# Forward pass of modulated transformer layers with attention, delta-rule and mixing blocks

A Trainium2 kernel in Tile, and a series of changes to it. Each change is traced through the code, then its result is given.

`PLAN` lists every weight unit in the order of its use, and `pump` loads the units ahead of use by DMA from the sync queue into the raw pools. A matrix unit is split on the scalar and vector engines into high and low `F32R` parts, and `mm3` or `mmt` accumulates three tensor-engine products in PSUM. A modulation unit is reduced against one condition vector, or two for `w_mod_2`, by `mod_unit`, one column at a time, and the eighth column of a chunk triggers the bias add. `get` and `flush` walk the plan in program order, so a chunk is complete only for instructions traced after its eighth unit. Tile orders reads, writes and slot reuse of each tile, and the phases open and close pools one after another.

## The inputs

The reference program's inputs, by name, type and shape:

~~~text
x: float32 [1, 256, 1024]
c: float32 [1, 1024]
positions: int32 [1, 256]
ada_w: float32 [2, 1024, 6144]
ada_b: float32 [2, 6144]
norm_mix_g: float32 [2, 1024]
norm_ffn_g: float32 [2, 1024]
attn_w_in: float32 [1, 1024, 3072]
attn_w_out: float32 [1, 1024, 1024]
gdn_w_in: float32 [1, 1024, 4112]
gdn_conv_w: float32 [1, 4, 3072]
gdn_a_log: float32 [1, 8]
gdn_dt_bias: float32 [1, 8]
gdn_norm_g: float32 [1, 128]
gdn_w_out: float32 [1, 1024, 1024]
ffn_w_in: float32 [2, 1024, 5632]
ffn_w_out: float32 [2, 2816, 1024]
final_norm_g: float32 [1024]
c_2: float32 [1, 1024]
ctx_2: float32 [1, 256, 1024]
c_ctx_2: float32 [1024]
w_mod_2: float32 [2, 1024, 9216]
b_mod_2: float32 [2, 9216]
ffn1_norm_2: float32 [2, 1024]
ffn1_w_in_2: float32 [2, 1024, 5632]
ffn1_w_out_2: float32 [2, 2816, 1024]
mix_norm_2: float32 [2, 1024]
w_in_2: float32 [2, 1024, 1696]
conv_w_2: float32 [2, 3, 256]
q_norm_2: float32 [2, 384]
w_uq_2: float32 [2, 384, 768]
kv_norm_2: float32 [2, 256]
w_ukv_2: float32 [2, 256, 1024]
w_out_2: float32 [2, 1024, 1024]
ffn2_norm_2: float32 [2, 1024]
ffn2_w_in_2: float32 [2, 1024, 5632]
ffn2_w_out_2: float32 [2, 2816, 1024]
final_norm_2: float32 [1024]
~~~

## The kernel

This version passes the check below. Parts that the changes do not touch are left out, as marked.

~~~python
import math
from contextlib import ExitStack
import numpy as np
import concourse.bass as bass
import concourse.tile as tile
from concourse import mybir
F32 = mybir.dt.float32
F32R = mybir.dt.float32r
I32 = mybir.dt.int32
AF = mybir.ActivationFunctionType
OP = mybir.AluOpType
AX = mybir.AxisListType
T = 256
D = 1024
KT = D // 128
FT = 2816 // 128
EPS = 1e-6
MODS_IN, MODS_OUT = 10, 10
THIRDS = [(0, 8), (8, 15), (15, 22)]
UNIT = 1024
NEG = -1.0e30
LOG_SET = "natural_log_exp_and_others"
SILU_SET = "silu_and_others"
ATTN_SCALE = 96.0 ** -0.5
def _mods(name, l, ch):
    return [("mod", (name, l, ch, m), [(name + "_t", l, ch * 1024 + m * 128, 0, 1024)]) for m in range(KT)]
def _cols(key, name, l, c0, w=128, kts=KT):
    return ("mat", key, [(name, l, kt * 128, c0, w) for kt in range(kts)])
def _rows(key, name, l, m, k0, k1):
    return ("mat", key, [(name, l, k * 128, m * 128, 128) for k in range(k0, k1)])
def _evenly(units, mods, a, b):
    n = len(units) - a - b
    out, k = [], 0
    for i, u in enumerate(units):
        out.append(u)
        while k < len(mods) and i >= a + k * n // len(mods):
            out.append(mods[k])
            k += 1
    return out
def _ffn_units(key, win, wout, l):
    u = []
    for t, (j0, j1) in enumerate(THIRDS):
        for j in range(j0, j1):
            u.append(_cols((key, "g", j), win, l, j * 128))
            u.append(_cols((key, "u", j), win, l, 2816 + j * 128))
        for m in range(KT):
            u.append(_rows((key, "o", t, m), wout, l, m, j0, j1))
    return u
def _mix_units(l):
    w = "w_in_2"
    u = [_cols(("kv", l, j), w, l, 1408 + j * 128) for j in range(2)]
    u.append(_cols(("kr", l), "w_kr", l, 0))
    u += [_cols(("ql", l, j), w, l, 1024 + j * 128) for j in range(3)]
    for n, o in (("f", 0), ("cc", 512), ("cx", 768), ("cb", 256)):
        u += [_cols((n, l, j), w, l, o + j * 128) for j in range(2)]
    u.append(("mat", ("uk", l), [("w_ukn", l, kt * 128, n * 128, 128) for n in range(4) for kt in range(2)]))
    u.append(("mat", ("ur", l), [("w_uqr", l, kt * 128, r * 128, 128) for r in range(2) for kt in range(3)]))
    for i in range(2):
        u.append(("mat", ("un", l, i), [("w_uqn", l, kt * 128, (2 * i + j) * 128, 128)
                                        for j in range(2) for kt in range(3)]))
        if i == 0:
            u.append(("mat", ("uv", l), [("w_ukv_v", l, kt * 128, 0, 512) for kt in range(2)]))
    u += [_rows(("mo", l, m), "w_out_2", l, m, 0, 8) for m in range(8)]
    return u
def plan():
    def A(l, *chs):
        return sum([_mods("ada_w", l, c) for c in chs], [])
    def B(l, *chs):
        return sum([_mods("w_mod_2", l, c) for c in chs], [])
    u = A(0, 1, 0)
    a = "attn_w_in"
    q = []
    for s, base in (("a", 0), ("b", 1536)):
        for m in range(4):
            q.append(_cols(("q" + s, m), a, 0, base + m * 128))
            q.append(_cols(("k" + s, m), a, 0, base + 512 + m * 128))
        for h in range(4):
            q.append(("mat", ("v" + s, h), [(a, 0, (2 * h + i) * 128, base + 1024, 512) for i in range(2)]))
    for s in range(2):
        for m in range(0, 8, 2):
            q.append(("mat", ("ao", s, m), [("attn_w_out", 0, (4 * s + k) * 128, (m + i) * 128, 128)
                                            for i in range(2) for k in range(4)]))
    u += _evenly(q, A(0, 2, 3, 4, 5), 4, 0)
    u += _evenly(_ffn_units(("f", 0), "ffn_w_in", "ffn_w_out", 0), A(1, 0, 1, 2), MODS_IN, MODS_OUT)
    g = "gdn_w_in"
    q = [("mat", ("ab",), [("gdn_ab", None, kt * 128, 0, 128) for kt in range(KT)])]
    for h in range(8):
        q += [_cols((s, h), g, 0, i * 1024 + h * 128) for i, s in enumerate("qkv")]
    q += [_cols(("z", h), g, 0, 3072 + h * 128) for h in range(8)]
    q += [_rows(("go", s, m), "gdn_w_out", 0, m, 4 * s, 4 * s + 4) for s in range(2) for m in range(8)]
    u += _evenly(q, A(1, 3, 4, 5), 0, 4)
    u += _evenly(_ffn_units(("f", 1), "ffn_w_in", "ffn_w_out", 1), B(0, 1, 0), MODS_IN, 2 * MODS_OUT)
    u += _evenly(_ffn_units(("f1", 0), "ffn1_w_in_2", "ffn1_w_out_2", 0), B(0, 2, 3, 4, 5, 6, 7, 8), 5, MODS_OUT)
    u += _mix_units(0)
    u += _evenly(_ffn_units(("f2", 0), "ffn2_w_in_2", "ffn2_w_out_2", 0), B(1, 0, 1, 2, 3), MODS_IN, MODS_OUT)
    u += _evenly(_ffn_units(("f1", 1), "ffn1_w_in_2", "ffn1_w_out_2", 1), B(1, 4, 5, 6, 7, 8), MODS_IN, MODS_OUT)
    u += _mix_units(1)
    u += _ffn_units(("f2", 1), "ffn2_w_in_2", "ffn2_w_out_2", 1)
    return u
PLAN = plan()
WIDTH = [sum(b[4] for b in x[2]) for x in PLAN]
OFFS = np.concatenate([[0], np.cumsum([w * 128 for w in WIDTH])]).tolist()
WTOTAL = OFFS[-1]
def pack_weights(inp):
    arr = dict(inp)
    g = inp["gdn_w_in"][0]
    ab = np.zeros((D, 128), np.float32)
    ab[:, 0:8] = g[:, 4096:4104]
    ab[:, 32:40] = g[:, 4104:4112]
    arr["gdn_ab"] = ab
    for n in ("ada_w", "w_mod_2"):
        arr[n + "_t"] = inp[n].transpose(0, 2, 1)
    arr["w_kr"] = np.tile(inp["w_in_2"][:, :, 1664:1696], (1, 1, 4))
    ukv = inp["w_ukv_2"].reshape(2, 256, 8, 128)
    arr["w_ukn"] = ukv[:, :, :, :64].reshape(2, 256, 512)
    arr["w_ukv_v"] = ukv[:, :, :, 64:].reshape(2, 256, 512)
    uq = inp["w_uq_2"].reshape(2, 384, 8, 96)
    arr["w_uqn"] = uq[:, :, :, :64].reshape(2, 384, 512)
    arr["w_uqr"] = uq[:, :, :, 64:].reshape(2, 384, 256)
    out = np.empty(WTOTAL, np.float32)
    for (kind, key, blocks), w, o in zip(PLAN, WIDTH, OFFS):
        v = out[o:o + 128 * w].reshape(128, w)
        c = 0
        for name, l, r0, c0, cw in blocks:
            a = arr[name] if l is None else arr[name][l]
            v[:, c:c + cw] = a[r0:r0 + 128, c0:c0 + cw]
            c += cw
    return out
def _vec(v):
    return np.ascontiguousarray(v.reshape(-1, 128).T)
COLS = {}
def _col_plan():
    o = 0
# ... lines 134 to 141 left out
NCOL = _col_plan()
def pack_cols(i):
    def pad(v):
        p = np.zeros((128, 1), np.float32)
        p[:v.size, 0] = v
        return p
    def lay(v):
        return np.concatenate([_vec(v[l]) for l in range(v.shape[0])], axis=1)
# ... lines 150 to 163 left out
def constants():
    c = {}
    p = np.arange(128)
    c["ident"] = np.eye(128)
    c["ones"] = np.ones((128, 128))
    c["triu"] = (p[:, None] <= p[None, :]) * 1.0
    c["tril"] = (p[:, None] >= p[None, :]) * 1.0
# ... lines 171 to 202 left out
    c["rot2"] = r2.T
    n = np.arange(256)
    an = 2 * np.pi * ((n[:, None] * n[None, :]) % 256) / 256.0
    cn = np.stack([np.cos(an), -np.sin(an)], 0).reshape(2, 2, 128, 256).transpose(2, 1, 0, 3)
    c["dft_n"] = cn.reshape(128, 1024)
    d = np.arange(64)
    ad = 2 * np.pi * ((d[:, None] * d[None, :]) % 64) / 64.0
    dd = np.zeros((128, 256))
    for g in range(2):
        s = slice(64 * g, 64 * g + 64)
        dd[s, 64 * g:64 * g + 64] = np.cos(ad) / 128.0
        dd[s, 128 + 64 * g:128 + 64 * g + 64] = np.sin(ad) / 128.0
    c["dft_d"] = dd
    f = np.float32
    row, col = (n // 64).astype(f), (n % 64).astype(f)
    inv = f(1.0) / (f(10000.0) ** (np.arange(0, 16, 2, dtype=f) / f(16.0)))
    ang = np.stack([row[:, None] * inv, col[:, None] * inv], 1).astype(f)
    ang = ang[:, np.array([0, 0, 1, 1]), :].reshape(256, 32).T
    c["rope2"] = np.concatenate([np.tile(np.cos(ang), (4, 1)), np.tile(np.sin(ang), (4, 1))], 1)
    return {k: np.ascontiguousarray(v.astype(np.float32)) for k, v in c.items()}
CONST = constants()
CONST_GROUPS = (("ident", "ones", "triu", "half", "rot1"),
                ("tril", "trimid", "upper", "m_causal", "m_sb", "m_lev"),
                ("rot2", "dft_n", "dft_d", "rope2"))
class Unit:
    def __init__(self, hi, lo):
        self.hi, self.lo = hi, lo
PHASES = {
    "attn": {"h": (512, 8), "qz": (512, 6), "v": (512, 4), "u": (256, 4), "og": (512, 8), "pz": (768, 3),
             "sm": (512, 2), "e": (768, 1), "pt": (768, 1), "tab": (512, 1), "t": (256, 2)},
    "ffn1": {"hb": (KT * 520, 1), "t": (256, 2), "s": (256, 4), "hid": (512, 11), "cnd": (1024, 2), "junk": (1024, 1)},
    "ffn2": {"h": (512, 16), "t": (256, 4), "s": (512, 2), "hid": (512, 18), "cnd": (1024, 2), "junk": (1024, 1)},
    "gdn": {"h": (512, 8), "t": (256, 2), "qk": (512, 5), "v": (256, 5), "at": (384, 4), "lt": (384, 4),
            "vb": (256, 4), "dec": (384, 2), "kb": (256, 1), "m": (512, 2), "dt": (512, 3), "d": (512, 2),
            "y": (512, 2), "uu": (512, 2), "os": (512, 4)},
    "mix": {"h": (512, 18), "t": (256, 2), "raw": (512, 6), "tmp": (512, 5), "o": (512, 8), "pt": (512, 4), "ru": (256, 1)},
}
LEAD = 2
FIRST = 2 * KT
AHEAD = 2
TAIL = 3
class Builder:
    RAW, RAWM, SPL = 6, 2, 5
    LOOK, LOOKS = 12, 3
    def __init__(self, tc, es, a):
        self.tc, self.nc, self.a = tc, tc.nc, a
        def pool(name, bufs=1, **k):
            return es.enter_context(tc.tile_pool(name=name, bufs=bufs, **k))
        self.cp = pool("const")
        self.xp = pool("x")
        self.rp = pool("raw", self.RAW)
        self.rm = pool("rawm", self.RAWM)
        self.sp = pool("spl", self.SPL)
        self.np_ = pool("norm")
        self.sm = pool("small", 8)
        self.pp = pool("psum", space=bass.MemoryType.PSUM)
        self.pos = self.pd = self.ps = 0
        self.raw, self.spl = {}, {}
        self.mod = {}
        self.nt = 0
        self.pes = None
        self.early = {}
        self.table_set, self.table_load, self.table_users = None, None, []
    def phase(self, name):
        if self.pes is not None:
            self.pes.close()
        self.pes = ExitStack()
        if name:
            self.tags = PHASES[name]
            self.wp = self.pes.enter_context(self.tc.tile_pool(name=name, bufs=1, reuse_waits="tile"))
    def named(self, tag):
        self.nt += 1
        return f"{tag}_{self.nt}"
    def t(self, tag, n=None, dt=F32):
        pool, (c, b) = (self.ep, self.early[tag]) if tag in self.early else (self.wp, self.tags[tag])
        return pool.tile([128, n or c], dt, name=self.named(tag), tag=tag, bufs=b)
    def col(self, n):
        return self.sm.tile([128, n], F32, name=self.named("s"), tag="s")
    def keep(self, n, name):
        return self.cp.tile([128, n], F32, name=name)
    def nrm(self, tag, n, bufs):
        return self.np_.tile([128, n], F32, name=self.named(tag), tag=tag, bufs=bufs)
    def psum(self, tag, bufs):
        return self.pp.tile([128, 512], F32, name=self.named("p" + tag), tag=tag, bufs=bufs)
    def mm(self):
        return self.psum("mm", 3)
    def ax(self):
        return self.psum("ax", 4)
    def pump(self):
        nc = self.nc
        while self.pd < min(len(PLAN), self.pos + self.LOOK):
            kind, n, i = PLAN[self.pd][0], WIDTH[self.pd], self.pd
            p, tag = (self.rp, "raw") if kind == "mat" or i < FIRST and i % 3 else (self.rm, "rawm")
            t = p.tile([128, UNIT], F32, name=f"r{i}", tag=tag)
            nc.sync.dma_start(t[:, :n], self.a["w"][OFFS[i]:OFFS[i] + 128 * n].rearrange("(p c) -> p c", p=128))
            self.raw[i] = t
            self.pd += 1
        ahead, i = 0, self.pos
        while i < self.pd and ahead < self.LOOKS:
            if PLAN[i][0] == "mat":
                ahead += 1
                if i >= self.ps:
                    n = WIDTH[i]
                    r = self.raw.pop(i)
                    h = self.sp.tile([128, UNIT], F32R, name=f"h{i}", tag="wh")
                    lo = self.sp.tile([128, UNIT], F32R, name=f"l{i}", tag="wl")
                    nc.scalar.copy(h[:, :n], r[:, :n])
                    nc.vector.tensor_tensor(lo[:, :n], r[:, :n], h[:, :n].bitcast(F32), op=OP.subtract)
                    self.spl[i] = Unit(h, lo)
                    self.ps = i + 1
            i += 1
    def get(self, key):
        self.flush()
        i = self.pos
        assert PLAN[i][1] == key, (PLAN[i][1], key)
        self.pump()
        self.pos += 1
        return self.spl.pop(i)
    def flush(self, n=len(PLAN)):
        end = self.pos + n
        while self.pos < min(end, len(PLAN)) and PLAN[self.pos][0] != "mat":
            self.pump()
            r = self.raw.pop(self.pos)
            self.mod_unit(PLAN[self.pos][1], r)
            self.pos += 1
    def mm3(self, out, u, j, ah, al, start, stop, w=128):
        nc = self.nc
        wh, wl = u.hi[:, j * w:j * w + w], u.lo[:, j * w:j * w + w]
        nc.tensor.matmul(out, wh, ah, start=start, stop=False)
        nc.tensor.matmul(out, wh, al, start=False, stop=False)
        nc.tensor.matmul(out, wl, ah, start=False, stop=stop)
    def mmt(self, out, ah, al, u, j, start, stop, w=512):
        nc = self.nc
        wh, wl = u.hi[:, j * w:j * w + w], u.lo[:, j * w:j * w + w]
        nc.tensor.matmul(out, ah, wh, start=start, stop=False)
        nc.tensor.matmul(out, ah, wl, start=False, stop=False)
        nc.tensor.matmul(out, al, wh, start=False, stop=stop)
    def gemm(self, u, h, c0, c1, p=None):
        p = self.mm()[:, :c1 - c0] if p is None else p
        k = len(h)
        for j, (ah, al) in enumerate(h):
            self.mm3(p, u, j, ah[:, c0:c1], al[:, c0:c1], j == 0, j == k - 1)
        return p
    def lead(self, units, h, c0, c1):
        ps = [(self.ax if i % 2 else self.mm)()[:, :c1 - c0] for i in range(len(units))]
        k = len(h)
        for j, (ah, al) in enumerate(h):
            for u, p in zip(units, ps):
                self.mm3(p, u, j, ah[:, c0:c1], al[:, c0:c1], j == 0, j == k - 1)
        return ps
    def pair(self, tag, n):
        if n <= T:
            t = self.t(tag, 512, F32R)
            return t[:, :n], t[:, T:T + n]
        return self.t(tag, 512, F32R)[:, :n], self.t(tag, 512, F32R)[:, :n]
    def split(self, src, hi, lo):
        self.nc.scalar.copy(hi, src)
        self.nc.vector.tensor_tensor(lo, src, hi.bitcast(F32), op=OP.subtract)
        return hi, lo
    def table(self, name):
        if name == self.table_set:
            return
        p = self.nc.scalar.preload_act_table_set(name)
        for i in self.table_users:
            self.after(p, i)
        self.table_set, self.table_load, self.table_users = name, p, []
    def after(self, i, j):
        self.tc.add_manual_dep(i.ins, j.ins.name, mybir.DependencyInfo(
            mybir.DependencyClass.NoSync, mybir.DependencyReason.DATA), reason="table order")
    def act(self, out, src, func, **k):
        self.table(LOG_SET if func in (AF.Exp, AF.Ln) else SILU_SET)
        i = self.nc.scalar.activation(out, src, func, **k)
        self.after(i, self.table_load)
        self.table_users.append(i)
    def condition(self, n, t):
        src = self.a["cond"][n:n + 1, :]
        self.nc.scalar.dma_start(t, bass.AP(tensor=src.tensor, offset=src.offset, ap=[[0, 128], [1, D]]))
        self.act(t, t, AF.Silu)
        return t
    def conditions(self):
        self.conds[1:] = [self.condition(n, self.t("cnd")) for n in (1, 2)]
    def mod_unit(self, key, r):
        nc = self.nc
        name, l, ch, m = key
        ns = 1 if name == "ada_w" else 2
        if m == 0:
            self.mod[name, l, ch] = self.keep(8 * ns, f"mod_{name}_{l}_{ch}")
        t = self.mod[name, l, ch]
        for s in range(ns):
            o = self.t("junk") if s < ns - 1 else r
            nc.vector.scalar_tensor_tensor(o, r, 1.0, self.conds[ns - 1 + s], op0=OP.mult, op1=OP.mult,
                                           accum_out=t[:, 8 * s + m:8 * s + m + 1])
        if m == KT - 1:
            o, _ = COLS["ada_b" if ns == 1 else "b_mod_2"]
            nch = 6 if ns == 1 else 9
            b = self.cols[:, o + (l * nch + ch) * 8:o + (l * nch + ch) * 8 + 8]
            for s in range(ns):
                v = t[:, 8 * s:8 * s + 8]
                nc.vector.tensor_tensor(v, v, b, op=OP.add)
                if ns == 2 and ch in (2, 8):
                    nc.vector.tensor_scalar(v, v, 0.5, None, op0=OP.mult)
    def gain(self, name, l, gname, ch):
        t = self.mod[name, l, ch]
        o = COLS[gname][0] + 8 * l
        ns = 1 if name == "ada_w" else 2
        r = self.keep(8 * ns, f"gain_{name}_{l}_{ch}")
        for s in range(ns):
            self.nc.vector.scalar_tensor_tensor(r[:, 8 * s:8 * s + 8], t[:, 8 * s:8 * s + 8], 1.0,
                                                self.cols[:, o:o + 8], op0=OP.add, op1=OP.mult)
        return r
    def rsq(self, ss, inv, eps=EPS):
        nc = self.nc
        r, y, a = self.nrm("r", T, 3), self.nrm("y", T, 2), self.nrm("a", T, 2)
        self.act(y, ss, AF.Ln, scale=inv, bias=self.eps[eps])
        self.act(y, y, AF.Exp, scale=-0.5)
        nc.scalar.activation(r, y, AF.Copy, scale=-0.5 * inv)
        nc.vector.tensor_tensor(a, y, y, op=OP.mult)
        nc.vector.scalar_tensor_tensor(a, ss, eps / inv, a, op0=OP.add, op1=OP.mult)
        nc.vector.scalar_tensor_tensor(r, a, -3.0 / inv, r, op0=OP.add, op1=OP.mult)
        return r
    def stats(self, total=KT, gains=None):
        return {"gains": gains, "acc": None, "first": {}, "n": {}, "total": total, "p": {}}
    def push(self, st, src, c0, c1):
# ... lines 426 to 443 left out
        if n == tot:
            for g in range(c0 // T, c1 // T):
                p = st["p"][g] = (self.ax() if g else self.psum("nm", 1))[:, :T]
                cg = slice(g * T, g * T + T)
                if tot > 1:
                    a = st["acc"] if tot > 2 else st["first"][g]
                    nc.tensor.matmul(p, self.ones, a[:, cg], start=True, stop=False)
                nc.tensor.matmul(p, self.ones, s[:, cg], start=tot == 1, stop=True)
    def enter(self, st, ns, A, B, lead):
        if callable(st):
# ... lines 454 to 480 left out
    def resid(self, m, p, c0, c1, gate):
        for s in range(c0 // T, c1 // T):
            v = self.x[m][:, s * T:s * T + T]
            self.nc.vector.scalar_tensor_tensor(v, p[:, s * T - c0:s * T + T - c0],
                                                gate[:, 8 * s + m:8 * s + m + 1], v, op0=OP.mult, op1=OP.add)
    def project_out(self, units, src, ns, gate, st, tail=True):
        n = ns * T
        lead = KT - TAIL if ns > 1 and tail else KT
        ps = self.lead([self.get(units(m)) for m in range(3)], src, 0, n) if ns == 1 else []
        for m in range(lead):
# ... lines 491 to 494 left out
        if lead < KT:
            us = [self.get(units(m)) for m in range(lead, KT)]
            for s in range(ns):
                for m in range(lead, KT):
                    p = self.gemm(us[m - lead], src, s * T, s * T + T)
                    self.resid(m, p, s * T, s * T + T, gate())
                    self.push(st, self.x[m], s * T, s * T + T)
    def ffn(self, key, st, ns, A, B, gate, more, before_last=None, conds=True):
        nc = self.nc
        n = ns * T
        hid, us = {}, {}
        def act_raw(j, pg, pu):
            g, s, b = self.t("s"), self.t("s"), self.col(2)
            for i, (p, v) in enumerate(((pg, g), (pu, s))):
                nc.scalar.copy(b[:, i:i + 1], p[:, T:T + 1])
                nc.vector.tensor_tensor(v, p[:, :T], r, op=OP.mult)
            self.act(g, g, AF.Silu, bias=b[:, 0:1])
            nc.vector.scalar_tensor_tensor(s, s, b[:, 1:2], g, op0=OP.add, op1=OP.mult)
            hid[j] = self.split(s, *self.pair("hid", T))
        def act(j, pg, pu, c0, c1):
            if ns == 1:
                return act_raw(j, pg, pu)
            s = self.t("s")
            self.act(s[:, :c1 - c0], pg, AF.Silu)
            nc.vector.tensor_tensor(s[:, :c1 - c0], s[:, :c1 - c0], pu, op=OP.mult)
            if j not in hid:
                hid[j] = self.pair("hid", n)
            self.split(s[:, :c1 - c0], hid[j][0][:, c0:c1], hid[j][1][:, c0:c1])
# ... lines 523 to 535 left out
        else:
            h = self.enter(st, ns, A, B, lead)
        if conds:
            self.conditions()
        new = self.stats(gains=more) if more is not False else None
# ... lines 541 to 552 left out
    def rope_tables(self):
        nc = self.nc
        pi = self.t("u", dt=I32)
        nc.scalar.dma_start(pi, bass.AP(tensor=self.a["pos"].tensor, offset=self.a["pos"].offset,
                                        ap=[[0, 128], [1, T]]))
        ang, kk, rr = self.t("u"), self.t("u"), self.t("u")
        nc.vector.tensor_copy(kk, pi)
        o = COLS["inv_freq"][0]
        nc.vector.tensor_scalar(ang, kk, self.cols[:, o:o + 1], None, op0=OP.mult)
        tab = self.t("tab")
        magic = 12582912.0
        c1, c2 = 6.28125, 0.0019350051879882812
        c3 = 2 * math.pi - c1 - c2
        for i, (sh, add) in enumerate(((0.25, math.pi / 2), (0.0, 0.0))):
            nc.vector.tensor_scalar(kk, ang, 1 / (2 * math.pi), sh, op0=OP.mult, op1=OP.add)
            nc.vector.tensor_scalar(kk, kk, magic, None, op0=OP.add)
            nc.vector.tensor_scalar(kk, kk, magic, None, op0=OP.subtract)
            nc.vector.scalar_tensor_tensor(rr, kk, -c1, ang, op0=OP.mult, op1=OP.add)
            nc.vector.scalar_tensor_tensor(rr, kk, -c2, rr, op0=OP.mult, op1=OP.add)
            nc.vector.scalar_tensor_tensor(rr, kk, -c3, rr, op0=OP.mult, op1=OP.add)
            if add:
                nc.vector.tensor_scalar(rr, rr, add, None, op0=OP.add)
            nc.vector.tensor_scalar(rr, rr, math.pi, -math.pi, op0=OP.min, op1=OP.max)
            self.act(tab[:, i * T:i * T + T], rr, AF.Sin)
        return tab[:, :T], tab[:, T:]
# ... lines 578 to 593 left out
    def headsplit(self, src):
        z = self.t("qz")
        self.nc.scalar.activation(z[:, :T], src, AF.Copy, scale=self.c0["half"][:, 0:1])
        self.nc.vector.tensor_scalar(z[:, T:], src, self.c0["half"][:, 1:2], None, op0=OP.mult)
        return z
# ... lines 599 to 642 left out
    def moba_scores(self, qkv, hp):
        nc = self.nc
        qz, ks, v = qkv
        P = self.t("pz").rearrange("p (a k) -> p a k", a=2)
# ... lines 647 to 692 left out
    def sb_weights(self, z, e):
        nc = self.nc
        tl = self.c["tril"]
        for a in range(2):
            c = self.ax()
            nc.tensor.matmul(c[:, 0:128], tl, e[:, a, 0:128], start=True, stop=True)
            nc.tensor.matmul(c[:, 128:256], tl, e[:, a, 128:256], start=True, stop=False)
            nc.tensor.matmul(c[:, 128:256], self.ones, e[:, a, 256:384], start=False, stop=True)
            nc.tensor.matmul(c[:, 256:384], tl, e[:, a, 256:384], start=True, stop=True)
            nc.vector.tensor_tensor(z[:, a], z[:, a], c[:, :384], op=OP.subtract)
        self.act(z, z, AF.Exp)
    def scale(self, st, A):
        r = self.rsq(st["p"][0], 1.0 / D)
        for k, x in enumerate(self.x):
            self.nc.vector.scalar_tensor_tensor(x[:, T:], x[:, :T], A[:, k:k + 1], r, op0=OP.mult, op1=OP.mult)
    def shift(self, B):
        h = [self.pair("h", T) for _ in range(KT)]
        for k, (hi, lo) in enumerate(h):
            t, b = self.x[k][:, T:], B[:, k:k + 1]
            self.nc.scalar.activation(hi, t, AF.Identity, bias=b)
            self.nc.vector.scalar_tensor_tensor(lo, t, b, hi.bitcast(F32), op0=OP.add, op1=OP.subtract)
        return h
    def attention(self, B, gate):
        h = self.shift(B)
        qa = self.moba_proj(h)
        P, oa, ob, ze = {}, [], [], {}
        for i in range(5):
            if i < 4:
                P[i] = self.moba_scores(qa, i)
            if i > 0:
                oa.append(self.moba_values(qa, i - 1, P[i - 1]))
        qb = self.sb_proj(h)
        for i in range(6):
            if i < 4:
                ze[i] = self.sb_scores(qb, i)
            if 0 < i < 5:
                self.sb_weights(*ze[i - 1])
            if i > 1:
                ob.append(self.av(ze[i - 2][0], qb[2], i - 2))
        new = self.stats()
        for s, o in ((0, oa), (1, ob)):
            for m in range(0, 8, 2):
                u = self.get(("ao", s, m))
                for i in range(2):
                    p = self.mm()[:, :T]
                    for j in range(4):
                        self.mm3(p, u, 4 * i + j, o[j][0], o[j][1], j == 0, j == 3)
                    self.resid(m + i, p, 0, T, gate())
                    if s:
                        self.push(new, self.x[m + i], 0, T)
        return new
    def gdn_gates(self, h):
# ... lines 745 to 747 left out
        dt, al = COLS["dt"][0], COLS["a_log"][0]
        na = self.keep(1, "neg_a")
        self.act(na, self.cols[:, al:al + 1], AF.Exp)
        nc.vector.tensor_scalar(na, na, -1.0, None, op0=OP.mult)
# ... lines 752 to 762 left out
        for tt in range(2):
            nc.tensor.transpose(q[:, 64 * tt:64 * tt + 64], g[0:64, 128 * tt:128 * tt + 128], self.ident[0:64, 0:64])
        gb = self.keep(128, "gb")
        nc.scalar.copy(gb, q[:, :128])
        self.gb = gb
        c = self.ax()
        for tt in range(2):
            nc.tensor.matmul(c[:, 8 * tt:8 * tt + 8], self.c["trimid"], gb[:, 64 * tt:64 * tt + 8],
                             start=True, stop=True)
        self.gc = self.keep(16, "gc")
        nc.vector.tensor_copy(self.gc, c[:, :16])
    def conv4(self, y, p, i):
        nc = self.nc
        o = COLS["gdn_conv"][0] + 4 * i
        w = [self.cols[:, o + j:o + j + 1] for j in range(4)]
        nc.scalar.activation(y, p, AF.Copy, scale=w[3])
        for sft in (1, 2, 3):
            nc.vector.scalar_tensor_tensor(y[:, sft:], p[:, :T - sft], w[3 - sft], y[:, sft:],
                                           op0=OP.mult, op1=OP.add)
# ... lines 782 to 793 left out
    def gdn_norm(self, qkv):
        nc = self.nc
        for qk, v in qkv:
            st = self.stats(1)
            self.push(st, qk, 0, 512)
            rq, rk = self.rsq(st["p"][0], 1.0), self.rsq(st["p"][1], 1.0)
            nc.vector.scalar_tensor_tensor(qk[:, :T], qk[:, :T], 128.0 ** -0.5, rq, op0=OP.mult, op1=OP.mult)
            nc.vector.tensor_tensor(qk[:, T:], qk[:, T:], rk, op=OP.mult)
    def bcol(self, i):
        return self.gb[:, i:i + 1].to_broadcast([128, 128])
# ... lines 804 to 839 left out
    def gdn_inverse(self, lts, dt):
        nc = self.nc
        lev = self.c["m_lev"]
        def masked(n, pair):
            m = self.t("m")
            mv = m.rearrange("p (h b t) -> p h b t", h=2, b=2)
            for a in range(2):
                nc.gpsimd.tensor_tensor(mv[:, a], pair[a].rearrange("p (b t) -> p b t", b=3)[:, 0::2, :],
                                        lev[:, None, n * 128:n * 128 + 128].to_broadcast([128, 2, 128]), op=OP.mult)
            return m
        def tr(src):
            p = self.ax()
            for i in range(4):
                nc.tensor.transpose(p[:, i * 128:i * 128 + 128], src[:, i * 128:i * 128 + 128], self.ident)
            t = self.t("d")
            nc.scalar.copy(t, p)
            return t
        def prod(a, b):
            p = self.ax()
            for i in range(4):
                s = slice(i * 128, i * 128 + 128)
                nc.tensor.matmul(p[:, s], a[:, s], b[:, s], start=True, stop=True)
            return p
        G = range(len(lts))
# ... lines 864 to 889 left out
    def gdn_read(self, mats, dt):
        nc = self.nc
        G = range(len(mats) // 2)
# ... lines 893 to 938 left out
        def zs():
            for hd in range(8):
                p = self.gemm(self.get(("z", hd)), h, 0, T)
                nc.scalar.copy(self.x[hd][:, T:], p)
                yield
        def gated(s):
            for hd, o in enumerate(os[s]):
                nc.gpsimd.tensor_tensor(o, o, self.x[4 * s + hd][:, T:], op=OP.mult)
            return [self.split(o, *self.pair("h", T)) for o in os[s]]
        def out(s, og):
            for m in range(KT):
                p = self.gemm(self.get(("go", s, m)), og, 0, T)
                self.resid(m, p, 0, T, gate())
                if s:
                    self.push(new, self.x[m], 0, T)
        def invert(mats):
            dt = {}
            return self.gdn_inverse([[mats[2 * g + a][1] for a in range(2)] for g in range(2)], dt), dt
        def together(*steps):
            steps = list(steps)
            while steps:
                for s in list(steps):
                    if next(s, steps) is steps:
                        steps.remove(s)
# ... lines 963 to 986 left out
    def mix(self, l, st, A, B, gate, ns):
        nc, c = self.nc, self.c
        no = T * ns
        raw, us = {}, {}
        first = (("kv", l, 0), ("kv", l, 1), ("kr", l), ("ql", l, 0))
        def put(key, p, c0, c1):
            if key not in raw:
                raw[key] = self.t("raw")
            nc.scalar.copy(raw[key][:, c0:c1], p)
        def lead(h, s):
            if s == 0:
                for key in first:
                    us[key] = self.get(key)
            keys = [key for key in first if key[0] != "ql" or s < ns]
            cc = (s * T, s * T + T)
            for key, p in zip(keys, self.lead([us[key] for key in keys], h, *cc)):
# ... lines 1003 to 1015 left out
        for j in (1, 2):
            put(("ql", l, j), self.gemm(self.get(("ql", l, j)), h, 0, no), 0, no)
        kv = [raw["kv", l, j] for j in range(2)]
        ql = [raw["ql", l, j] for j in range(3)]
        kr = raw["kr", l]
        normed(kv, "kv_norm_2", 512)
        normed(ql, "q_norm_2", no)
# ... lines 1023 to 1027 left out
        K = []
# ... lines 1029 to 1043 left out
        V = []
# ... lines 1045 to 1058 left out
    def fourier(self, l, h, ns):
# ... lines 1060 to 1068 left out
        for s in range(ns):
            P = []
# ... lines 1071 to 1122 left out
    def latent(self, u, j, ql, no):
        ps = self.mm()
        for kt in range(3):
            self.mm3(ps[:, :no], u, 3 * j + kt, ql[kt][0], ql[kt][1], kt == 0, kt == 2)
        return ps[:, :no]
    def rotated(self, l, ql, no):
        u = self.get(("ur", l))
        out = []
        for r in range(2):
            q = self.t("raw")
            self.nc.scalar.copy(q[:, :no], self.latent(u, r, ql, no))
            out.append(q)
# ... lines 1135 to 1137 left out
    def queries(self, l, p, ql, qr, no):
# ... lines 1139 to 1141 left out
        ps = self.latent(self.un, p % 2, ql, no)
        a, b = self.t("raw"), self.t("raw")
        r, j = qr[p // 2], 64 * (p % 2)
        nc.gpsimd.memset(b[32:64, :no], 0.0)
# ... lines 1146 to 1150 left out
    def weights(self, q, k):
        s = self.mm()[:, :k.shape[-1]]
        self.nc.tensor.matmul(s, q, k, start=True, stop=True)
        P = self.t("tmp")[:, :k.shape[-1]]
        self.softmax_rows(s[:, None, :], 1, ATTN_SCALE, P[:, None, :])
        return P
    def turned(self, P):
        n = P.shape[-1]
        p = self.ax()[:, :n]
        for b in range(n // 128):
            self.nc.tensor.transpose(p[:, 128 * b:128 * b + 128], P[:, 128 * b:128 * b + 128], self.ident)
        pt = self.t("pt")[:, :n]
        self.nc.scalar.copy(pt, p)
        return pt
    def attend(self, queries, K, V, ns, out):
        nc = self.nc
        Q = {0: queries(0)}
        blocks = [(p, s, qt) for p in range(4) for s in range(ns) for qt in range(2)]
        P, o = {}, None
        for i in range(len(blocks) + AHEAD):
            pts = [self.turned(w) for w in P.pop(i - AHEAD)] if i >= AHEAD else None
            if i < len(blocks):
                p, s, qt = blocks[i]
                q0, k0 = s * T + 128 * qt, s * T
                P[i] = [self.weights(Q[p][a][:, q0:q0 + 128], K[2 * p + a][:, k0:]) for a in range(2)]
                if i % (2 * ns) == 2 * ns - 2 and p < 3:
                    Q[p + 1] = queries(p + 1)
            if pts:
                p, s, qt = blocks[i - AHEAD]
                if qt == 0:
                    o = self.psum("nm", 1)
                nb = 4 - 2 * s
                for b in range(nb):
                    for a in range(2):
                        h = slice(128 * p + 64 * a, 128 * p + 64 * a + 64)
                        nc.tensor.matmul(o[64 * a:64 * a + 64, 128 * qt:128 * qt + 128], V[2 * s + b][:, h],
                                         pts[a][:, 128 * b:128 * b + 128], start=b == 0, stop=b == nb - 1)
                if qt == 1:
                    nc.scalar.copy(out[p][:, s * T:s * T + T], o[:, :T])
    def load_consts(self, i, tag):
        names = CONST_GROUPS[i]
        n = sum(CONST[x].shape[1] for x in names)
        t = self.cp.tile([128, n], F32, name=f"const{i}", tag=tag)
        self.nc.sync.dma_start(t, self.a[f"const{i}"])
        o, c = 0, {}
        for x in names:
            c[x] = t[:, o:o + CONST[x].shape[1]]
            o += CONST[x].shape[1]
        return c
    def scaled(self, r, gname):
        o = COLS[gname][0]
        for k in range(KT):
            v = self.x[k][:, :T]
            self.nc.vector.scalar_tensor_tensor(v, v, self.cols[:, o + k:o + k + 1], r, op0=OP.mult, op1=OP.mult)
            yield k, v
    def build(self):
        nc, a = self.nc, self.a
        self.cols = self.keep(NCOL, "cols")
        nc.sync.dma_start(self.cols, a["cols"])
        self.conds = [self.condition(0, self.keep(D, "cond")), None, None]
        self.phase("attn")
        self.rope = self.rope_tables()
        g0 = self.load_consts(0, "cst0")
        self.c0 = g0
        self.ident, self.ones, self.triu = g0["ident"], g0["ones"], g0["triu"]
        self.pump()
        self.x = []
        for k in range(KT):
            t = self.xp.tile([128, 512], F32, name=f"x{k}")
            nc.scalar.dma_start(t[:, :T], a["xT"][:, k])
            self.x.append(t)
        self.eps = {}
        for e in (EPS, EPS * EPS):
            self.eps[e] = self.keep(1, f"eps{e}")
            nc.vector.memset(self.eps[e], e)
        self.table(LOG_SET)
        st = self.stats()
        for k in range(KT):
            self.push(st, self.x[k], 0, T)
        def mods(name, l, i, gname):
            self.flush()
            return self.gain(name, l, gname, i + 1), self.mod[name, l, i], lambda: self.mod[name, l, i + 2]
        first = {}
        def context():
            new = self.stats()
            for k in range(KT):
                nc.scalar.dma_start(self.x[k][:, T:], a["ctxT"][:, k])
                self.push(new, self.x[k], T, 512)
            self.early = {"h": (512, 16)}
            h = first["h"] = [self.pair("h", 512) for _ in range(KT)]
            self.early = {}
            first["mods"] = self.gain("w_mod_2", 0, "ffn1_norm_2", 1), self.mod["w_mod_2", 0, 0]
            self.enter_stream(self.rsq(new["p"][1], 1.0 / D), 1, *first["mods"], h)
        for l in range(2):
            if l:
                self.phase("gdn")
                st = self.gdn(st, *mods("ada_w", l, 0, "norm_mix_g"))
            else:
                self.flush(KT)
                self.scale(st, self.gain("ada_w", 0, "norm_mix_g", 1))
                self.flush()
                st = self.attention(self.mod["ada_w", 0, 0], lambda: self.mod["ada_w", 0, 2])
            self.dump(f"x{2 * l}")
            self.phase("ffn1")
            es2 = ExitStack()
            if l:
                self.ep = es2.enter_context(self.tc.tile_pool(name="early", bufs=1, side="right", reuse_waits="tile"))
            A, B, gate = mods("ada_w", l, 3, "norm_ffn_g")
            st = self.ffn(("f", l), st, 1, A, B, gate, COLS["final_norm_g"][0] if l else None,
                          before_last=context if l else None, conds=l == 1)
            self.dump(f"x{2 * l + 1}")
        def change(lead):
            s1, s2 = st["p"][0], st["p"][1]
            v = self.t("t")
            nc.scalar.copy(v, s1)
            nc.vector.scalar_tensor_tensor(v, v, EPS, s2, op0=OP.mult, op1=OP.add)
            r = self.rsq(v, 1.0 / D, EPS * EPS)
            r1 = self.rsq(s1, 1.0 / D)
            lead(first["h"], 1)
            A, B = first["mods"]
            g = self.keep(KT, "gain_x")
            o = COLS["final_norm_g"][0]
            nc.vector.tensor_tensor(g, A[:, :KT], self.cols[:, o:o + KT], op=OP.mult)
            self.enter_stream(r, 0, g, B, first["h"])
            lead(first["h"], 0)
            for _ in self.scaled(r1, "final_norm_g"):
                pass
            return first["h"]
        self.dump("x3")
        self.c = self.load_consts(2, "cst1")
        w = "w_mod_2"
        for l in range(2):
            last = l == 1
            if l:
                self.phase("ffn2")
                A, B, gate = mods(w, l, 0, "ffn1_norm_2")
                st = self.ffn(("f1", l), st, 2, A, B, gate, None)
            else:
                self.phase("ffn2")
                self.flush()
                st = self.ffn(("f1", 0), change, 2, *first["mods"], lambda: self.mod[w, 0, 2], None)
                es2.close()
            self.dump(f"y{l}a")
            self.phase("mix")
# ... lines 1295 to 1298 left out
            A, B, gate = mods(w, l, 6, "ffn2_norm_2")
            st = self.ffn(("f2", l), st, 1 if last else 2, A, B, gate, None, conds=not last)
            self.dump(f"y{l}c")
        for k, v in self.scaled(self.rsq(st["p"][0], 1.0 / D), "final_norm_2"):
            (nc.sync if k % 2 else nc.scalar).dma_start(a["out"][:, k], v)
        self.phase(None)
        assert self.pos == len(PLAN)
    def dump(self, name):
        pass
def body(tc, a):
    with ExitStack() as es:
        Builder(tc, es, a).build()
def arrays(inputs):
    inp = {k: np.asarray(v) for k, v in inputs.items()}
    r = {"w": pack_weights(inp), "cols": pack_cols(inp), "pos": np.ascontiguousarray(inp["positions"]).reshape(1, T),
         "cond": np.stack([inp["c"][0], inp["c_2"][0], inp["c_ctx_2"]])}
    for n, k in (("xT", "x"), ("ctxT", "ctx_2")):
        r[n] = np.ascontiguousarray(inp[k][0].T.reshape(KT, 128, T).transpose(1, 0, 2))
# ... lines 1317 to 1319 left out
def kernel(**inputs):
    import concourse.bacc as _bacc
    import concourse.tile as _tile
    from concourse import mybir as _mybir
    from concourse.bass_utils import run_bass_kernel_spmd as _run
# ... lines 1325 to 1327 left out
    for name, v in data.items():
        a[name] = nc.dram_tensor(name, v.shape, _mybir.dt.from_np(v.dtype), kind="ExternalInput").ap()
    a["out"] = nc.dram_tensor("out", (128, KT, T), F32, kind="ExternalOutput").ap()
# ... lines 1331 to 1336 left out
~~~

## The check

Each version is built for the chip and then run in the instruction-level simulator with its race detector on. The run must end, and the outputs must be finite and agree with the reference within bounds. A version can fail by a data race (a PSUM bank conflict among them), a semaphore race, a deadlock, NaN or inf, wrong values, a read of memory that it has not written, or a refusal by the build. The simulator fills memory that was never written with NaN and refuses most reads of bytes that still belong to an earlier tile. Tile gives a tile its slot at its first write; tiles of one tag take their slots in the order in which the code first writes them, while other ready work may be reordered; a deadlock over slots is found when the kernel is built.

## Change 1, to the kernel above

~~~diff
--- before.py
+++ after.py
@@ -80,19 +80,20 @@
         for m in range(0, 8, 2):
             q.append(("mat", ("ao", s, m), [("attn_w_out", 0, (4 * s + k) * 128, (m + i) * 128, 128)
                                             for i in range(2) for k in range(4)]))
-    u += _evenly(q, A(0, 2, 3, 4, 5), 4, 0)
-    u += _evenly(_ffn_units(("f", 0), "ffn_w_in", "ffn_w_out", 0), A(1, 0, 1, 2), MODS_IN, MODS_OUT)
+    u += _evenly(q, A(0, 2, 3, 4), 4, 0)
+    u += _evenly(_ffn_units(("f", 0), "ffn_w_in", "ffn_w_out", 0), A(0, 5) + A(1, 0, 1), 2, MODS_OUT)
     g = "gdn_w_in"
     q = [("mat", ("ab",), [("gdn_ab", None, kt * 128, 0, 128) for kt in range(KT)])]
     for h in range(8):
         q += [_cols((s, h), g, 0, i * 1024 + h * 128) for i, s in enumerate("qkv")]
     q += [_cols(("z", h), g, 0, 3072 + h * 128) for h in range(8)]
     q += [_rows(("go", s, m), "gdn_w_out", 0, m, 4 * s, 4 * s + 4) for s in range(2) for m in range(8)]
-    u += _evenly(q, A(1, 3, 4, 5), 0, 4)
+    u += _evenly(q, A(1, 2, 3, 4, 5), 0, 4)
     u += _evenly(_ffn_units(("f", 1), "ffn_w_in", "ffn_w_out", 1), B(0, 1, 0), MODS_IN, 2 * MODS_OUT)
-    u += _evenly(_ffn_units(("f1", 0), "ffn1_w_in_2", "ffn1_w_out_2", 0), B(0, 2, 3, 4, 5, 6, 7, 8), 5, MODS_OUT)
+    u += _evenly(_ffn_units(("f1", 0), "ffn1_w_in_2", "ffn1_w_out_2", 0), B(0, 2, 3, 4, 5, 6, 7), 5, MODS_OUT)
     u += _mix_units(0)
-    u += _evenly(_ffn_units(("f2", 0), "ffn2_w_in_2", "ffn2_w_out_2", 0), B(1, 0, 1, 2, 3), MODS_IN, MODS_OUT)
+    q = _ffn_units(("f2", 0), "ffn2_w_in_2", "ffn2_w_out_2", 0)
+    u += _evenly(q[:16], B(0, 8), 4, 3) + _evenly(q[16:], B(1, 0, 1, 2, 3), 0, MODS_OUT)
     u += _evenly(_ffn_units(("f1", 1), "ffn1_w_in_2", "ffn1_w_out_2", 1), B(1, 4, 5, 6, 7, 8), MODS_IN, MODS_OUT)
     u += _mix_units(1)
     u += _ffn_units(("f2", 1), "ffn2_w_in_2", "ffn2_w_out_2", 1)
@@ -238,11 +239,10 @@
     "mix": {"h": (512, 18), "t": (256, 2), "raw": (512, 6), "tmp": (512, 5), "o": (512, 8), "pt": (512, 4), "ru": (256, 1)},
 }
 LEAD = 2
-FIRST = 2 * KT
 AHEAD = 2
 TAIL = 3
 class Builder:
-    RAW, RAWM, SPL = 6, 2, 5
+    RAW, SPL = 9, 5
     LOOK, LOOKS = 12, 3
     def __init__(self, tc, es, a):
         self.tc, self.nc, self.a = tc, tc.nc, a
@@ -251,7 +251,6 @@
         self.cp = pool("const")
         self.xp = pool("x")
         self.rp = pool("raw", self.RAW)
-        self.rm = pool("rawm", self.RAWM)
         self.sp = pool("spl", self.SPL)
         self.np_ = pool("norm")
         self.sm = pool("small", 8)
@@ -291,9 +290,8 @@
     def pump(self):
         nc = self.nc
         while self.pd < min(len(PLAN), self.pos + self.LOOK):
-            kind, n, i = PLAN[self.pd][0], WIDTH[self.pd], self.pd
-            p, tag = (self.rp, "raw") if kind == "mat" or i < FIRST and i % 3 else (self.rm, "rawm")
-            t = p.tile([128, UNIT], F32, name=f"r{i}", tag=tag)
+            n, i = WIDTH[self.pd], self.pd
+            t = self.rp.tile([128, UNIT], F32, name=f"r{i}", tag="raw")
             nc.sync.dma_start(t[:, :n], self.a["w"][OFFS[i]:OFFS[i] + 128 * n].rearrange("(p c) -> p c", p=128))
             self.raw[i] = t
             self.pd += 1
@@ -1207,7 +1205,9 @@
         nc, a = self.nc, self.a
         self.cols = self.keep(NCOL, "cols")
         nc.sync.dma_start(self.cols, a["cols"])
-        self.conds = [self.condition(0, self.keep(D, "cond")), None, None]
+        es1 = ExitStack()
+        right = es1.enter_context(self.tc.tile_pool(name="cond", bufs=1, side="right"))
+        self.conds = [self.condition(0, right.tile([128, D], F32, name="cond")), None, None]
         self.phase("attn")
         self.rope = self.rope_tables()
         g0 = self.load_consts(0, "cst0")
@@ -1252,6 +1252,8 @@
                 st = self.attention(self.mod["ada_w", 0, 0], lambda: self.mod["ada_w", 0, 2])
             self.dump(f"x{2 * l}")
             self.phase("ffn1")
+            if l:
+                es1.close()
             es2 = ExitStack()
             if l:
                 self.ep = es2.enter_context(self.tc.tile_pool(name="early", bufs=1, side="right", reuse_waits="tile"))
~~~

The change moves modulation chunks to later stretches of the plan, merges `raw` and `rawm` into one nine-slot pool, and puts `cond` in a right-side pool closed as the second `ffn1` begins. Two things are to be checked: whether all eight units of `("ada_w", 0, 5)` precede the first `resid` that reads that gate, and whether every `ada_w` `mod_unit` is written before `es1.close()`.

`_ffn_units` makes 68 units, and units 16 to 23 are the outputs `("o", 0, m)` of the first third. With `a` = 2 and `b` = 10, `_evenly` has `n` = 56 for 24 modulation units, so number `k` goes behind unit 2 + k * 56 // 24. For `k` = 7 that is unit 18.

With `ns == 1`, `project_out` runs `self.get(units(m)) for m in range(3)`, which ends with unit 18, and `get` flushes only what stands before the unit it returns. The loop over `m` takes these three products while `mod_unit` has run for columns 0 to 6. The bias add sits under `if m == KT - 1:`, so `resid` for rows 0, 1 and 2 multiplies by finite gate columns that lack the `ada_b` bias.

The delta-net stretch has 49 units and `n` = 45, so its last `ada_w` unit goes behind unit 43. The `get` of unit 44 runs it, ahead of `es1.close()`, and this place holds. The first place leaves wrong sums in three row blocks of `self.x`.

Verdict: it gives wrong values.

Result: the version gave wrong values.

~~~text
output 0 (1, 256, 1024): relative error 8.137e-02 (under 2e-2 is asked for); farthest at (0, 204, 730): -7.960028171539307 for 7.516860485076904
~~~

## Change 2, to the kernel above

This one passes the check and is taken as given; later changes start from it.

~~~diff
--- before.py
+++ after.py
@@ -80,19 +80,21 @@
         for m in range(0, 8, 2):
             q.append(("mat", ("ao", s, m), [("attn_w_out", 0, (4 * s + k) * 128, (m + i) * 128, 128)
                                             for i in range(2) for k in range(4)]))
-    u += _evenly(q, A(0, 2, 3, 4, 5), 4, 0)
-    u += _evenly(_ffn_units(("f", 0), "ffn_w_in", "ffn_w_out", 0), A(1, 0, 1, 2), MODS_IN, MODS_OUT)
+    u += _evenly(q, A(0, 2, 3, 4), 4, 0)
+    q = _ffn_units(("f", 0), "ffn_w_in", "ffn_w_out", 0)
+    u += _evenly(q[:16], A(0, 5), 2, 3) + _evenly(q[16:], A(1, 0, 1), 0, MODS_OUT)
     g = "gdn_w_in"
     q = [("mat", ("ab",), [("gdn_ab", None, kt * 128, 0, 128) for kt in range(KT)])]
     for h in range(8):
         q += [_cols((s, h), g, 0, i * 1024 + h * 128) for i, s in enumerate("qkv")]
     q += [_cols(("z", h), g, 0, 3072 + h * 128) for h in range(8)]
     q += [_rows(("go", s, m), "gdn_w_out", 0, m, 4 * s, 4 * s + 4) for s in range(2) for m in range(8)]
-    u += _evenly(q, A(1, 3, 4, 5), 0, 4)
+    u += _evenly(q, A(1, 2, 3, 4, 5), 0, 4)
     u += _evenly(_ffn_units(("f", 1), "ffn_w_in", "ffn_w_out", 1), B(0, 1, 0), MODS_IN, 2 * MODS_OUT)
-    u += _evenly(_ffn_units(("f1", 0), "ffn1_w_in_2", "ffn1_w_out_2", 0), B(0, 2, 3, 4, 5, 6, 7, 8), 5, MODS_OUT)
+    u += _evenly(_ffn_units(("f1", 0), "ffn1_w_in_2", "ffn1_w_out_2", 0), B(0, 2, 3, 4, 5, 6, 7), 5, MODS_OUT)
     u += _mix_units(0)
-    u += _evenly(_ffn_units(("f2", 0), "ffn2_w_in_2", "ffn2_w_out_2", 0), B(1, 0, 1, 2, 3), MODS_IN, MODS_OUT)
+    q = _ffn_units(("f2", 0), "ffn2_w_in_2", "ffn2_w_out_2", 0)
+    u += _evenly(q[:16], B(0, 8), 4, 3) + _evenly(q[16:], B(1, 0, 1, 2, 3), 0, MODS_OUT)
     u += _evenly(_ffn_units(("f1", 1), "ffn1_w_in_2", "ffn1_w_out_2", 1), B(1, 4, 5, 6, 7, 8), MODS_IN, MODS_OUT)
     u += _mix_units(1)
     u += _ffn_units(("f2", 1), "ffn2_w_in_2", "ffn2_w_out_2", 1)
@@ -238,11 +240,10 @@
     "mix": {"h": (512, 18), "t": (256, 2), "raw": (512, 6), "tmp": (512, 5), "o": (512, 8), "pt": (512, 4), "ru": (256, 1)},
 }
 LEAD = 2
-FIRST = 2 * KT
 AHEAD = 2
 TAIL = 3
 class Builder:
-    RAW, RAWM, SPL = 6, 2, 5
+    RAW, SPL = 9, 5
     LOOK, LOOKS = 12, 3
     def __init__(self, tc, es, a):
         self.tc, self.nc, self.a = tc, tc.nc, a
@@ -251,7 +252,6 @@
         self.cp = pool("const")
         self.xp = pool("x")
         self.rp = pool("raw", self.RAW)
-        self.rm = pool("rawm", self.RAWM)
         self.sp = pool("spl", self.SPL)
         self.np_ = pool("norm")
         self.sm = pool("small", 8)
@@ -291,9 +291,8 @@
     def pump(self):
         nc = self.nc
         while self.pd < min(len(PLAN), self.pos + self.LOOK):
-            kind, n, i = PLAN[self.pd][0], WIDTH[self.pd], self.pd
-            p, tag = (self.rp, "raw") if kind == "mat" or i < FIRST and i % 3 else (self.rm, "rawm")
-            t = p.tile([128, UNIT], F32, name=f"r{i}", tag=tag)
+            n, i = WIDTH[self.pd], self.pd
+            t = self.rp.tile([128, UNIT], F32, name=f"r{i}", tag="raw")
             nc.sync.dma_start(t[:, :n], self.a["w"][OFFS[i]:OFFS[i] + 128 * n].rearrange("(p c) -> p c", p=128))
             self.raw[i] = t
             self.pd += 1
@@ -1207,7 +1206,9 @@
         nc, a = self.nc, self.a
         self.cols = self.keep(NCOL, "cols")
         nc.sync.dma_start(self.cols, a["cols"])
-        self.conds = [self.condition(0, self.keep(D, "cond")), None, None]
+        es1 = ExitStack()
+        right = es1.enter_context(self.tc.tile_pool(name="cond", bufs=1, side="right"))
+        self.conds = [self.condition(0, right.tile([128, D], F32, name="cond")), None, None]
         self.phase("attn")
         self.rope = self.rope_tables()
         g0 = self.load_consts(0, "cst0")
@@ -1252,6 +1253,8 @@
                 st = self.attention(self.mod["ada_w", 0, 0], lambda: self.mod["ada_w", 0, 2])
             self.dump(f"x{2 * l}")
             self.phase("ffn1")
+            if l:
+                es1.close()
             es2 = ExitStack()
             if l:
                 self.ep = es2.enter_context(self.tc.tile_pool(name="early", bufs=1, side="right", reuse_waits="tile"))
~~~

## Change 3, on top of change 2

~~~diff
--- before.py
+++ after.py
@@ -93,8 +93,7 @@
     u += _evenly(_ffn_units(("f", 1), "ffn_w_in", "ffn_w_out", 1), B(0, 1, 0), MODS_IN, 2 * MODS_OUT)
     u += _evenly(_ffn_units(("f1", 0), "ffn1_w_in_2", "ffn1_w_out_2", 0), B(0, 2, 3, 4, 5, 6, 7), 5, MODS_OUT)
     u += _mix_units(0)
-    q = _ffn_units(("f2", 0), "ffn2_w_in_2", "ffn2_w_out_2", 0)
-    u += _evenly(q[:16], B(0, 8), 4, 3) + _evenly(q[16:], B(1, 0, 1, 2, 3), 0, MODS_OUT)
+    u += _evenly(_ffn_units(("f2", 0), "ffn2_w_in_2", "ffn2_w_out_2", 0), B(0, 8) + B(1, 0, 1, 2, 3), MODS_IN, MODS_OUT)
     u += _evenly(_ffn_units(("f1", 1), "ffn1_w_in_2", "ffn1_w_out_2", 1), B(1, 4, 5, 6, 7, 8), MODS_IN, MODS_OUT)
     u += _mix_units(1)
     u += _ffn_units(("f2", 1), "ffn2_w_in_2", "ffn2_w_out_2", 1)
~~~

The change spreads `B(0, 8)` and `B(1, 0, 1, 2, 3)` with a single `_evenly` call over all `("f2", 0)` units, starting at `MODS_IN` and ending `MODS_OUT` before the end. Two things are to be checked: whether `self.conds[1:]` is set before the first of these units reaches `mod_unit`, and whether `("w_mod_2", 0, 8)` has its bias and factor before the first `resid` reads it.

The stretch has 68 units and 40 modulation units, and `MODS_IN` and `MODS_OUT` leave `n` = 48. The first modulation unit goes behind unit 10, so the `get` of unit 11 meets it. `ffn` is called with `conds=not last`, which is true here, and runs `self.conditions()` after `enter`, whose lead covers `LEAD = 2` gate and up pairs, units 0 to 3. The condition tiles are set in time.

Number `k` goes behind unit 10 + k * 48 // 40. For `k` = 4 to 7 that gives units 14, 16, 17 and 18. Outputs `("o", 0, m)` start at unit 16. With `ns` = 2, `ps` is empty and `project_out` handles one `m` after another.

When unit 16 is fetched, only columns 0 to 4 have been reduced. The eighth column, with the `b_mod_2` add and the multiplication by 0.5 under `if m == KT - 1:`, waits for the `get` of unit 19. `resid` for rows 0, 1 and 2 has by then read `self.mod[w, 0, 8]` without bias and at twice its scale. The residual is finite and wrong.

Verdict: it gives wrong values.

Result: the version gave wrong values.

~~~text
output 0 (1, 256, 1024): relative error 3.672e-01 (under 2e-2 is asked for); farthest at (0, 115, 486): 11.257197380065918 for -21.92049217224121
~~~

## Change 4, on top of change 2

~~~diff
--- before.py
+++ after.py
@@ -93,8 +93,7 @@
     u += _evenly(_ffn_units(("f", 1), "ffn_w_in", "ffn_w_out", 1), B(0, 1, 0), MODS_IN, 2 * MODS_OUT)
     u += _evenly(_ffn_units(("f1", 0), "ffn1_w_in_2", "ffn1_w_out_2", 0), B(0, 2, 3, 4, 5, 6, 7), 5, MODS_OUT)
     u += _mix_units(0)
-    q = _ffn_units(("f2", 0), "ffn2_w_in_2", "ffn2_w_out_2", 0)
-    u += _evenly(q[:16], B(0, 8), 4, 3) + _evenly(q[16:], B(1, 0, 1, 2, 3), 0, MODS_OUT)
+    u += _evenly(_ffn_units(("f2", 0), "ffn2_w_in_2", "ffn2_w_out_2", 0), B(0, 8) + B(1, 0, 1, 2, 3), 4, MODS_OUT)
     u += _evenly(_ffn_units(("f1", 1), "ffn1_w_in_2", "ffn1_w_out_2", 1), B(1, 4, 5, 6, 7, 8), MODS_IN, MODS_OUT)
     u += _mix_units(1)
     u += _ffn_units(("f2", 1), "ffn2_w_in_2", "ffn2_w_out_2", 1)
~~~

The change replaces the two `_evenly` calls for `("f2", 0)` by one that spreads `B(0, 8) + B(1, 0, 1, 2, 3)` from unit 4 to `MODS_OUT` before the end. Two things are to be checked: whether the last unit of `("w_mod_2", 0, 8)` comes before the first output unit whose `resid` reads that gate, and whether `conditions` has run before the first of these units reaches `mod_unit`.

The stretch has 68 units, and with `a` = 4 and `b` = 10 there are `n` = 54 positions for 40 modulation units. Number `k` goes behind unit 4 + k * 54 // 40. For `k` = 0 to 7 these are units 4, 5, 6, 8, 9, 10, 12 and 13. Output units start at 16, so the `get` of unit 14 runs the eighth `mod_unit` with its bias add and its factor 0.5. Every `resid` that reads `self.mod[w, 0, 8]` is traced later. The last unit of `B(1, 0, 1, 2, 3)` goes behind 4 + 2106 // 40 = 56, so those chunks also end inside the stretch.

`flush` inside `get` handles only modulation units that stand before the unit being fetched. The first one stands behind unit 4, so the `get` of unit 5 is the first to meet it. Before `self.conditions()`, `enter` has the lead of `LEAD = 2` gate and up pairs, units 0 to 3. The call passes `conds=not last`, true for `l` = 0, so `conds[1]` and `conds[2]` are fresh tiles of this phase at that point.

Verdict: it passes the check.

Result: the version passed the check.

## Change 5, on top of change 2

~~~diff
--- before.py
+++ after.py
@@ -80,9 +80,8 @@
         for m in range(0, 8, 2):
             q.append(("mat", ("ao", s, m), [("attn_w_out", 0, (4 * s + k) * 128, (m + i) * 128, 128)
                                             for i in range(2) for k in range(4)]))
-    u += _evenly(q, A(0, 2, 3, 4), 4, 0)
-    q = _ffn_units(("f", 0), "ffn_w_in", "ffn_w_out", 0)
-    u += _evenly(q[:16], A(0, 5), 2, 3) + _evenly(q[16:], A(1, 0, 1), 0, MODS_OUT)
+    u += _evenly(q, A(0, 2, 3, 4, 5), 4, 0)
+    u += _evenly(_ffn_units(("f", 0), "ffn_w_in", "ffn_w_out", 0), A(1, 0, 1, 2), MODS_IN, MODS_OUT)
     g = "gdn_w_in"
     q = [("mat", ("ab",), [("gdn_ab", None, kt * 128, 0, 128) for kt in range(KT)])]
     for h in range(8):
~~~

The change puts `A(0, 5)` back among the attention units and spreads `A(1, 0, 1, 2)` over the first feed-forward, while the delta-net stretch keeps `A(1, 2, 3, 4, 5)`. Two things are to be checked: whether `keep` can serve every request for `mod_ada_w_1_2` that the plan makes, and whether the tile in `self.mod["ada_w", 1, 2]` is complete when `gdn` reads its gate.

`A(1, 2)` now stands in two stretches, so `mod_unit` reaches `m == 0` for this chunk twice and calls `keep` twice with the name `mod_ada_w_1_2`. The pool has `bufs` of 1, so the two tiles of this name take one slot in turn. The first tile is touched by eight reductions and one bias add, the last behind unit 10 + 23 * 48 // 24 = 56 of the first feed-forward. Nothing else reads it: `gain` takes chunks 1 and 4 of `l` = 1, the shifts are chunks 0 and 3, and the gate is a lambda that is not called yet. Its release depends only on earlier work, so the second tile's first write gets the slot.

The second pass rebinds `self.mod["ada_w", 1, 2]` at its first column. The delta-net stretch has `n` = 45 for 32 units, so the eighth column and bias add come behind unit 7 * 45 // 32 = 9. The first `("go", 0, 0)` is unit 33, and `out` calls `gate()` there, which returns this complete tile. `pack_weights` follows `PLAN`, so the repeated units carry the same weights.

Verdict: it passes the check.

Result: the version passed the check.

## Change 6, on top of change 2

~~~diff
--- before.py
+++ after.py
@@ -243,7 +243,7 @@
 AHEAD = 2
 TAIL = 3
 class Builder:
-    RAW, SPL = 9, 5
+    RAW, RAWM, SPL = 6, 2, 5
     LOOK, LOOKS = 12, 3
     def __init__(self, tc, es, a):
         self.tc, self.nc, self.a = tc, tc.nc, a
~~~

The change sets `RAW` to 6 instead of 9 and adds a class constant `RAWM` of 2, with all weight units still loaded through the one `raw` tag. Two things are to be checked: whether six slots allow a schedule when `pump` writes loads up to `LOOK` units ahead, and whether each unit's split or `mod_unit` can finish without a later load that needs its slot.

`pump` writes loads up to `LOOK` = 12 units ahead, all under the tag `raw`, in plan order. With six slots, the load of unit `i` waits until enough earlier units have released theirs, while other ready work may go ahead of it. `RAWM` is read by no line of `pump` or `__init__`, and the pool shrinks from 36 KiB to 24 KiB, so space is no obstacle. The lookahead only becomes shorter in effect.

A slot is freed by the split of a matrix unit or by the reductions of `mod_unit`. `mod_unit` needs its own load and the condition tiles, which arrive through the scalar queue and take no raw slot. A split needs its own load and one of five `wh` and `wl` slots, one of which is free once the fifth matrix unit before it and all earlier ones are done. The printed groups hold at most four units for joint matmuls, as `first` in `mix` does, so that earlier unit's matmuls need no unit beyond the one being split. Every wait points to a lower plan index, so no circle closes, and each tile keeps its bytes until its readers are done.

Verdict: it passes the check.

Result: the version passed the check.
